# A change to a kernel

A Trainium2 kernel in raw Bass. Each change is traced through the code before it is run; then its result is given, and at the end why.

## The inputs

From the reference program:

~~~python
D_MODEL = 1024
BATCH = 1
SEQ = 512
DEPTH = 1
MLSTM_HEADS = 4
MLSTM_HEAD_DIM = D_MODEL // 8
MLSTM_WIDTH = MLSTM_HEADS * MLSTM_HEAD_DIM
HGRN_HEADS = 4
HGRN_HEAD_DIM = D_MODEL // 8
HGRN_WIDTH = HGRN_HEADS * HGRN_HEAD_DIM
MIX_WIDTH = MLSTM_WIDTH + HGRN_WIDTH
CONV_WIDTH = 4
MLSTM_CHUNK = 64
HGRN_CHUNK = 16
D_FF = ((8 * D_MODEL // 3 + 255) // 256) * 256
FFN_RESIDUAL_WEIGHT = 0.5
EPS = 1e-6
N_MOD = 9
M_NEG = -1e30
PROJ_SPLITS = [MLSTM_WIDTH, MLSTM_WIDTH, MLSTM_WIDTH, MLSTM_WIDTH, 2 * MLSTM_HEADS,
               HGRN_WIDTH, HGRN_WIDTH, HGRN_WIDTH, HGRN_WIDTH]
PROJ_WIDTH = sum(PROJ_SPLITS)
PROJ_IDX = list(np.cumsum(PROJ_SPLITS)[:-1])
DEPTH_2 = 2
GRID_W = 64
N_MIXERS = 2
NA_HEADS = 16
NA_HEAD_DIM = D_MODEL // NA_HEADS
NA_KH = 8
NA_KW = 16
DA_HEADS = 8
DA_HEAD_DIM = D_MODEL // (2 * DA_HEADS)
Q_BLOCK = 128
T5_BUCKETS = 32
T5_MAX_DIST = 128
D_FF_2 = 2816
CONV_WIDTH_2 = 3
PLE_DIM = 256
N_NORMS = 5
N_A_LAYERS = (DEPTH_2 + 1) // 2
def setup_inputs(seed=0):
    out = dict(first_inputs(seed))
    for name, value in second_inputs(seed + 1).items():
        if name != "x":
            out[name + "_2"] = value
    return out
def setup_inputs(seed=0):
    import zlib
    import numpy as np
    out = dict(_drawn_inputs(seed))
    spreads = {}
    factors = {'ffn1_pre_g': 4.535,
     'ffn1_post_g': 5.387,
     'mlstm_conv_b': 37.939,
     'hgrn_norm_g': 13.445,
     'ffn2_pre_g': 4.961,
     'ffn2_post_g': 6.058,
     't5_table_2': 8.0,
     'ffn_conv_b_2': 3.868,
     'mlstm_norm_g': 4.097,
     'da_subln_g_2': 7.377,
     'hgrn_lb_logits': 3.153}
    for name, (base, spread) in spreads.items():
        noise = np.random.default_rng([zlib.crc32(name.encode()), seed]).standard_normal(out[name].shape)
        drawn = base * np.exp(spread * noise) if base else spread * noise
        out[name] = __import__('jax').numpy.asarray(drawn.astype(out[name].dtype))
    for name, factor in factors.items():
        out[name] = (out[name] * factor).astype(out[name].dtype)
    return out
~~~

## The kernel

This version passes the check below. Parts that the changes do not touch are left out, as marked.

~~~python
from contextlib import ExitStack
import numpy as np
import concourse.bass as bass
from concourse import mybir
F32 = mybir.dt.float32
F32R = mybir.dt.float32r
U8 = mybir.dt.uint8
ALU = mybir.AluOpType
ACT = mybir.ActivationFunctionType
P = 128
D = 1024
S = 512
KT = D // P
F = 2816
FT = F // P
UC = 256
UNIT = KT * UC
J = F // UC
# ... lines 19 to 25 stand in the diff
BIG = 1e30
LAMBDA_INIT = 0.8 - 0.6 * float(np.exp(-0.3))
BIAS_ROW = 1024
LEVELS = 9
CHUNKS = ((0, 8), (8, 8), (16, 6))
VECS = (("c", 8), ("ada_b", 72), ("ffn1_pre", 8), ("ffn1_post", 8), ("mix_pre", 8), ("mix_post", 8),
        ("ffn2_pre", 8), ("ffn2_post", 8), ("conv_w", 32), ("conv_b", 8), ("mnorm", 4), ("hnorm", 4),
        ("lb", 8), ("norm_g", 80), ("subln", 1), ("fconv_w", 132), ("fconv_b", 44))
VOFF = {}
_at = 0
for _name, _n in VECS:
    VOFF[_name] = _at
    _at += _n
NVEC = _at
class Steps:
    def __init__(self, eng, sem):
        self.eng, self.sem, self.n, self.reg, self.k = eng, sem, 0, None, 0
    def step(self, ins):
        ins.then_inc(self.sem, 1)
        self.n += 1
    def wait(self):
        self.eng.wait_ge(self.sem, self.n if self.reg is None else self.reg * self.k + self.n)
    def do(self, ins):
        self.step(ins)
        self.wait()
# ... lines 51 to 56 left out
def build(nc, A, out):
    ctx = ExitStack()
    with ctx:
        def sb(name, shape, dt=F32, where=ctx):
            return where.enter_context(nc.sbuf_tensor(name, shape, dt))
        def sem(name):
            return ctx.enter_context(nc.semaphore(name))
# ... lines 64 to 69 stand in the diff
        wh = sb("wh", [P, 2, UNIT], F32R)
        wl = sb("wl", [P, 2, UNIT], F32R)
        A2 = sb("tmpA", [P, 2, S])
        B2 = sb("tmpB", [P, 2, S + 4])
        C2 = sb("tmpC", [P, 2, S])
        acc = sb("acc", [P, S])
        R = sb("rstd", [P, S])
        vec = sb("vec", [P, NVEC])
        small = sb("small", [64, 8])
# ... lines 79 to 84 stand in the diff
        coef = sb("coef", [P, 6, KT])
# ... lines 86 to 91 stand in the diff
        with ExitStack() as c:
# ... lines 93 to 102 stand in the diff
            mo = sb("mo", [P, NH, S], F32, c)
            hq = sb("hq", [P, NH, S], F32, c)
            hk = sb("hk", [P, NH, S], F32, c)
            hf = sb("hf", [P, NH, S], F32, c)
            hv = sb("hv", [P, TT, S], F32, c)
            hg = sb("hg", [P, NH, S], F32, c)
# ... lines 109 to 130 left out
        G = [ctx.enter_context(nc.psum_tensor(f"G{i}", [P, S], F32)) for i in range(4)]
        X = [ctx.enter_context(nc.psum_tensor(f"X{i}", [P, S], F32)) for i in range(4)]
        loaded = [sem("loaded0"), sem("loaded1")]
        ada_done = sem("ada_done")
        hi = sem("hi")
        lo = sem("lo")
# ... lines 137 to 156 stand in the diff
        gate_out = sem("gate_out")
        up_out = sem("up_out")
        hidh_ready = sem("hidh_ready")
# ... lines 160 to 174 left out
        wexp = sem("wexp")
        wdiag = sem("wdiag")
# ... lines 177 to 183 left out
        lv_m = sem("lv_m")
        lv_p = sem("lv_p")
        lv_c = sem("lv_c")
# ... lines 187 to 193 stand in the diff
        o_ready = sem("o_ready")
        att_s = sem("att_s")
        att_m = sem("att_m")
# ... lines 197 to 208 left out
        dve_sem = sem("dve_steps")
# ... lines 210 to 215 left out
        units = []
# ... lines 217 to 230 left out
        for layer in range(2):
# ... lines 232 to 248 left out
        def unit_dma(n):
            name, i = units[n]
            slot = raw[:, n % 2, :]
# ... lines 252 to 273 left out
        NORMS = ["pre", "post", "pre", "post", "pre", "post"] + ["pre", "post", "pre", "post", "pre"] * 2
        PRE = [NORMS[:e].count("pre") for e in range(len(NORMS))]
        POST = [NORMS[:e].count("post") for e in range(len(NORMS))]
        def pre_scale(e):
            if e < 6:
                i = PRE[e]
                return coef[:, i, :], mod[:, 24 * i:24 * i + 8]
            layer, w = divmod(e - 6, 5)
            at = VOFF["norm_g"] + (layer * 5 + w) * 8
            return vec[:, at:at + 8], None
# ... lines 284 to 301 left out
        def raw3(s):
            return raw[:, s, :].rearrange("p (k n) -> p k n", n=UC)
# ... lines 304 to 309 left out
        def head_bank(x):
            return G[2] if x < 2 * NH else G[x % 2]
        def OHI(x):
            return x + 1 if x < 2 * NH else x + 17
        rows_dram = nc.dram_tensor("t5_rows", (8, BIAS_ROW), F32, kind="Internal").ap()
        block = ctx.enter_context(nc.Block())
        @block.sync
        def _(sp):
# ... lines 318 to 334 stand in the diff
                dst, src = unit_dma(n)
                sp.dma_start(dst, src).then_inc(loaded[n % 2], 16)
            n = 0
            while n < NU:
# ... lines 339 to 349 stand in the diff
                    n += 1
            sp.wait_ge(h_ready, H_END)
            sp.dma_start(out.rearrange("(k p) t -> p k t", p=P), h[:, :, :]).then_inc(out_sem, 16)
            sp.wait_ge(out_sem, 16)
# ... lines 354 to 359 stand in the diff
                for k in range(KT):
# ... lines 361 to 386 stand in the diff
                if layer == 1:
                    pool.wait_ge(rows_out, 16)
                pool.wait_ge(done, DONE(UB[f"qkv{layer}"] - 1))
                for b in range(heads):
                    n = first + b
                    if b >= 2:
# ... lines 393 to 421 stand in the diff
            vecs, consts = A["vecs"], A["consts"]
            act.dma_start(vec[:, :], vecs).then_inc(consts_in, 16)
            act.dma_start(small[:, :], A["small"]).then_inc(consts_in, 16)
            act.dma_start(cst[:, :], consts).then_inc(consts_in, 16)
            act.dma_start(A2[:, :, :], A["levels"].rearrange("p (a s) -> p a s", a=2)).then_inc(consts_in, 16)
            act.dma_start(onehot[:, :], A["onehot"]).then_inc(consts_in, 16)
            act.dma_start(t5[:, :], A["t5_table_2"]).then_inc(consts_in, 16)
            act.dma_start(h[:, :, :], A["xT"].rearrange("(k p) t -> p k t", p=P)).then_inc(x_in, 16)
            act.wait_ge(consts_in, 96)
            nc.scalar.activation(silc[:, :], vec[:, VOFF["c"]:VOFF["c"] + KT], ACT.Silu).then_inc(setup_act, 1)
# ... lines 432 to 448 stand in the diff
                n = KT * e + k
# ... lines 450 to 463 stand in the diff
                for k in range(KT):
                    act.wait_ge(h_ready, h_base(e) + k + 1)
                    if next_squares:
                        square(e + 1, k, h[:, k, :])
            def product_out(e, q, n, yo):
                act.wait_ge(done, DONE(n))
                for i in range(2):
                    nc.scalar.activation(yo[:, 2 * q + i, :], G[2 * (q % 2) + i][:, :], ACT.Copy)\
                        .then_inc(yo_ready, 1)
                act.wait_ge(yo_ready, KT * POST[e] + 2 * q + 2)
                for i in range(2):
                    square(e, 2 * q + i, yo[:, 2 * q + i, :])
# ... lines 476 to 482 stand in the diff
                            if i == 0:
                                act.wait_ge(conv_ready, j * 2 + (FT * (f - 2) + 2))
                            x = nc.scalar.activation(B2[:, i, 1:S + 1], G[i][:, :], ACT.Copy)
                        else:
                            if i == 0:
# ... lines 488 to 494 stand in the diff
                            act.wait_ge(conv_ready, j * 2 + (FT * (f - 2) + i + 3))
                            b = vec[:, VOFF["fconv_b"] + FT * (f - 2):VOFF["fconv_b"] + FT * (f - 1)]
                            nc.scalar.activation(A2[:, i, :], C2[:, i, :], ACT.Gelu_apprx_tanh,
                                                 bias=b[:, bass.ds(j * 2 + i, 1)]).then_inc(sg_ready, 1)
                    act.wait_ge(up_out, j + (J * f + 2))
# ... lines 500 to 508 left out
            def product(name, e, yo):
                for i in range(4):
                    n = UB[name] + i
                    split_hi(n + 1, (n + 1) % 2)
                    product_out(e, i, n, yo)
# ... lines 514 to 521 stand in the diff
            def mix():
                u = UB["mix"]
                nconv = 0
                for i, (kind, half) in enumerate(MIX):
# ... lines 526 to 529 left out
                    act.wait_ge(done, DONE(n))
                    bank = G[2 * (i % 2):2 * (i % 2) + 2]
                    for t in range(2):
                        c = 2 * half + t
                        if kind in "qk":
                            if nconv + t >= 2:
                                act.wait_ge(mconv, nconv + t - 1)
                            nc.scalar.activation(B2[:, t, 3:S + 3], bank[t][:, :], ACT.Copy).then_inc(evac, 1)
                        elif kind in ("v", "hi"):
                            dst = (mv if kind == "v" else hv)[:, 2 * t:2 * t + 2, half * UC:(half + 1) * UC]
                            nc.scalar.activation(dst, bank[t][:, :].rearrange("p (a c) -> p a c", a=2),
                                                 ACT.Copy).then_inc(evac, 1)
# ... lines 542 to 544 left out
                        else:
                            dst, fn = {"hf": (hk, ACT.Sigmoid), "hq": (hq, ACT.Silu), "mo": (mo, ACT.Sigmoid),
                                       "hg": (hg, ACT.Silu)}[kind]
                            nc.scalar.activation(dst[:, c, :], bank[t][:, :], fn).then_inc(evac, 1)
                    if kind in "qk":
                        for t in range(2):
# ... lines 551 to 553 left out
                            nc.scalar.activation(mqk[:, tile, :], C2[:, t, :], ACT.Silu, bias=b).then_inc(msilu, 1)
# ... lines 555 to 558 left out
                nc.scalar.activation(C2[0:4, 1, :], C2[0:4, 1, :], ACT.Ln, bias=1.0).then_inc(row_l, 1)
                for t in range(NH):
                    act.wait_ge(fg_ready, t + 1)
                    nc.scalar.activation(hf[:, t, :], hf[:, t, :], ACT.Ln).then_inc(ln_ready, 1)
                for x in range(NH):
                    for j in range(TT):
# ... lines 565 to 569 left out
                        nc.scalar.activation(C2[:, n % 2, 0:w], B2[:, n % 2, 0:w], ACT.Exp, scale=-1.0)\
                            .then_inc(wexp, 1)
# ... lines 572 to 574 left out
                    nc.scalar.activation(B2[:, 1, 0:S], G[1][:, :], ACT.Abs).then_inc(em_ready, 1)
                    head_norm(x)
                    head_hi(x, x, x)
                for x in range(NH):
                    for i in range(1, LEVELS + 1):
# ... lines 580 to 587 left out
                        nc.scalar.activation(ex[:, :, 1, :], d[:, :, 1, :], ACT.Exp).then_inc(lv_e, 1)
                    head_norm(NH + x)
                    head_hi(NH + x, NH + x, NH + x)
            def qkv(layer):
                name = f"qkv{layer}"
                for i in range(12):
                    n = UB[name] + i
                    split_hi(n + 1, (n + 1) % 2)
                    act.wait_ge(done, DONE(n))
                    for t in range(2):
                        bank = G[2 * (i % 2) + t]
# ... lines 599 to 601 left out
                        elif i < 8:
                            nc.scalar.activation(ak[:, 2 * (i - 4) + t, :], bank[:, :], ACT.Copy).then_inc(evac, 1)
# ... lines 604 to 628 left out
            def na_hi(x):
                r = 64 * (x % 2)
                act.wait_ge(att_o, x + 1)
                nc.scalar.activation(yh[r:r + 64, x // 2, :], G[x % 2][r:r + 64, :], ACT.Copy).then_inc(o_hi, 1)
# ... lines 633 to 645 left out
            def ple(layer, e):
# ... lines 647 to 649 left out
                nc.scalar.activation(ph[:, :, :], p32[:, :, :], ACT.Copy).then_inc(ph_ready, 1)
                name = f"gate{layer}"
                for i in range(4):
                    n = UB[name] + i
                    split_hi(n + 1, (n + 1) % 2)
                    act.wait_ge(done, DONE(n))
# ... lines 656 to 658 left out
                if UB[f"proj{layer}"] + 1 < NU:
                    n = UB[f"proj{layer}"] + 1
                    split_hi(n, n % 2)
                    for k in range(KT):
                        act.wait_ge(h_ready, h_base(e) + k + 1)
                        square(e + 1, k, h[:, k, :])
# ... lines 665 to 675 stand in the diff
            post(3, True)
            pre(4)
            ffn(1, 5)
            post(5, True)
# ... lines 680 to 695 left out
        def _(dve):
# ... lines 697 to 703 left out
            nc.vector.tensor_tensor(lamc[0:64, 1:2], small[:, 2:3], small[:, 3:4], ALU.mult).then_inc(setup_dve, 1)
            dve.wait_ge(setup_act, 2)
            st.do(nc.vector.tensor_tensor(lbc[:, 1, :], lbv[:, 0:4], lbv[:, 4:8], ALU.add))
            st.do(nc.vector.reciprocal(lbc[:, 2, :], lbc[:, 1, :]))
            st.step(nc.vector.tensor_tensor(lbc[:, 0, :], lbv[:, 0:4], lbc[:, 2, :], ALU.mult))
            st.do(nc.vector.tensor_tensor(lbc[:, 1, :], lbv[:, 4:8], lbc[:, 2, :], ALU.mult))
            dve.wait_ge(setup_act, 3)
            st.do(nc.vector.tensor_tensor(lamc[:, 2:3], lamc[:, 1:2], lamc[:, 0:1], ALU.subtract))
# ... lines 712 to 742 stand in the diff
                        .then_inc(y_ready, 1)
# ... lines 744 to 756 stand in the diff
                    nc.vector.scalar_tensor_tensor(h[:, k, :], A2[:, k % 2, :], c[:, k:k + 1], h[:, k, :],
                                                   ALU.mult, ALU.add).then_inc(h_ready, 1)
            def ffn(f):
                u, conv, tb = UB[f"ffn{f}"], f >= 2, FT * f
                if conv:
                    dve.wait_ge(y_ready, KT * (PRE[E_PRE[f"ffn{f}"]] + 1))
# ... lines 763 to 769 left out
                with dve.Fori(0, J) as j:
                    st.enter(j, 4 if conv else 0)
                    split_lo(u + 1, (u + 1) % 2, j)
                    if conv:
                        dve.wait_ge(gate_out, j + (J * f + 2))
# ... lines 775 to 783 left out
                    dve.wait_ge(done, j * 2 + DONE(u + 1))
                    for i in range(2):
                        if conv:
                            dve.wait_ge(sg_ready, j * 2 + (FT * (f - 2) + i + 1))
                        elif i == 0:
                            dve.wait_ge(gate_out, j + (J * f + 2))
# ... lines 790 to 798 left out
                for s in range(12):
                    n = u + 2 * J + s + 1
                    split_lo(n, n % 2)
            def product(name):
                for i in range(4):
                    n = UB[name] + i + 1
# ... lines 805 to 813 stand in the diff
                else:
                    st.do(nc.vector.scalar_tensor_tensor(o, o, gain, R[:, :], ALU.mult, ALU.mult))
                    nc.vector.tensor_tensor(o, o, gate, ALU.mult).then_inc(ho2_ready, 1)
# ... lines 817 to 822 left out
            def mix():
                u, ev = UB["mix"], EV["mix"]
                dve.wait_ge(y_ready, KT * (PRE[2] + 1))
# ... lines 826 to 851 left out
                nc.vector.tensor_scalar(xf, xf, small[0:4, 5:6], None, ALU.add).then_inc(row_x, 1)
# ... lines 853 to 870 left out
                nc.vector.tensor_copy(uT[:, :], X[1][:, 0:TT * NH]).then_inc(uT_ready, 1)
                dve.wait_ge(uT_ready, 1)
                for x in range(NH):
                    for j in range(TT):
# ... lines 875 to 877 left out
                        if n >= 2:
                            dve.wait_ge(wexp, n - 1)
# ... lines 880 to 883 left out
                        dve.wait_ge(wdiag, n + 1)
# ... lines 885 to 897 left out
                for x in range(NH):
                    dve.wait_ge(ln_ready, x + 1)
                    if x:
                        dve.wait_ge(nd_mm, NH + x)
# ... lines 902 to 905 left out
                    def copy_level(i):
                        n = (LEVELS + 1) * x + i
                        dve.wait_ge(lv_p, n + 1)
                        bank = X[2 + n % 2]
# ... lines 910 to 944 left out
                    nc.vector.tensor_copy(A2[:, x % 2, :], G[0][:, :]).then_inc(ho_ready, 1)
                    g = vec[:, VOFF["hnorm"] + x:VOFF["hnorm"] + x + 1]
                    head_norm(NH + x, g, hg[:, x, :], NH + x)
            def bias(b):
                dve.wait_ge(flip_mm, b + 1)
                for i, w in ((0, 512), (1, NAB - 512)):
                    dst = nbias[:, b % 2, 512 * i:512 * i + w]
                    src = G[2 + i][:, 0:w]
                    if b < 16:
                        ins = nc.vector.tensor_tensor(
# ... lines 955 to 960 left out
            def add_bias(n, band, qt):
# ... lines 962 to 967 left out
                nc.vector.tensor_tensor_reduce(out=pb[:, s, :], in0=X[n % 2][:, :], in1=nbias[:, band % 2, c:c + S],
                                               scale=1.0, scalar=3.0e38, op0=ALU.add, op1=ALU.min,
# ... lines 970 to 994 left out
            def attend_da():
                dve.wait_ge(evac, EV["qkv1"] + 24)
                for step in range(32 + 5):
# ... lines 998 to 1005 left out
                    if 0 <= t < 32:
# ... lines 1007 to 1013 left out
                        nc.vector.scalar_tensor_tensor(pb[:, s, :], pb[:, s + 1, :], sm[:, 17 + s:18 + s],
                                                       pb[:, s, :], ALU.mult, ALU.add).then_inc(att_p, 1)
                    if step >= 8 and step % 4 == 0:
                        x = (step - 8) // 4
                        dve.wait_ge(att_o, 16 + x + 1)
                        nc.vector.tensor_copy(A2[:, x % 2, :], G[x % 2][:, :]).then_inc(ho_ready, 1)
# ... lines 1020 to 1024 left out
            def ple(layer, e):
# ... lines 1026 to 1034 left out
                for t in range(KT):
                    if t % 2 == 0:
                        dve.wait_ge(done, DONE(u) - 3 + t // 2)
                    nc.vector.tensor_tensor(A2[:, t % 2, :], G[t % 4][:, :], pgate[:, t, :], ALU.mult)\
                        .then_inc(pj, 1)
                    dve.wait_ge(pj, KT * layer + t + 1)
                    nc.vector.tensor_tensor(h[:, t, :], h[:, t, :], A2[:, t % 2, :], ALU.add).then_inc(h_ready, 1)
                if u + 1 < NU:
                    split_lo(u + 1, (u + 1) % 2)
# ... lines 1044 to 1049 stand in the diff
            product("mixo")
            post(3, yo_mix)
            pre(4)
            ffn(1)
            post(5, yo_ffn)
            e = 6
            for layer in range(2):
# ... lines 1057 to 1063 left out
                post(e + 1, yo_att)
                pre(e + 2)
                ffn(2 + layer)
                post(e + 3, yo_ffn)
                ple(layer, e + 4)
                e += 5
# ... lines 1070 to 1094 stand in the diff
                for i, (w, x) in enumerate(((slot_h, xh), (slot_l, xh), (slot_h, xl))):
                    a, b = (x, w) if swap else (w, x)
# ... lines 1097 to 1123 stand in the diff
                    q, (k0, kn) = s // 3, CHUNKS[s % 3]
                    weights_in(n)
                    if s % 3 == 0 and q >= 2:
                        pe.wait_ge(yo_ready, KT * POST[e + 1] + 2 * (q - 2) + 2)
# ... lines 1128 to 1132 left out
                    ins.then_inc(done, 1)
            def product(name, e, o_count):
                pe.wait_ge(o_ready, o_count)
                for i in range(4):
                    n = UB[name] + i
                    weights_in(n)
                    if i >= 2:
                        pe.wait_ge(yo_ready, KT * POST[e] + 2 * (i - 2) + 2)
                    unit_mm(n, n % 2, G[2 * (i % 2):2 * (i % 2) + 2]).then_inc(done, 1)
# ... lines 1142 to 1148 left out
            def head_stat(x):
                pe.wait_ge(hsq, x + 1)
                nc.tensor.matmul(head_bank(x)[:, :], onesH[:, :], C2[:, 0, :], start=True, stop=True)\
                    .then_inc(hmm, 1)
            def mix():
                ev = EV["mix"]
                for i, (kind, half) in enumerate(MIX):
# ... lines 1156 to 1168 left out
                    ins.then_inc(done, 1)
# ... lines 1170 to 1176 left out
                pe.wait_ge(msilu, 2 * NH)
                for x in range(NH):
# ... lines 1179 to 1181 left out
                    nc.tensor.matmul(X[1][:, :], sel, pair[0:4, 0, :], start=True, stop=True).then_inc(mb_mm, 1)
# ... lines 1183 to 1201 left out
                    pe.wait_ge(warg, TT * (x + 1))
                    nc.tensor.matmul(X[1][:, :], sel, pair[0:4, 1, :], start=True, stop=True).then_inc(mt_mm, 1)
                    head_stat(x)
                for x in range(NH):
                    pe.wait_ge(fg_ready, x + 1)
                    for i in range(LEVELS + 1):
                        n = (LEVELS + 1) * x + i
                        bank = X[2 + n % 2]
# ... lines 1210 to 1243 left out
            def qkv(layer, e):
                ev = EV[f"qkv{layer}"]
                for i in range(12):
# ... lines 1247 to 1255 left out
                    ins.then_inc(done, 1)
# ... lines 1257 to 1316 left out
            def ple(layer, e):
                stat(e)
                ev = EV[f"gate{layer}"]
                for i in range(4):
# ... lines 1321 to 1324 left out
                    unit_mm(n, n % 2, G[2 * (i % 2):2 * (i % 2) + 2], KT * PRE[e] if i == 0 else None)\
                        .then_inc(done, 1)
# ... lines 1327 to 1330 left out
                for t in range(KT):
                    if t >= 4:
                        pe.wait_ge(pj, KT * layer + t - 3)
                    for k in range(2):
                        c = slice(k * D + t * P, k * D + (t + 1) * P)
                        ins = passes(G[t % 4][:, :], wh[:, n % 2, c], wl[:, n % 2, c], ph[:, k, :], pl[:, k, :],
                                     k == 0, k == 1)
# ... lines 1338 to 1343 stand in the diff
            mix()
            product("mixo", 3, 8)
# ... lines 1346 to 1380 left out
def _constants():
# ... lines 1382 to 1384 left out
    col, key = np.arange(P)[:, None] % 64, np.arange(64)[None, :]
# ... lines 1386 to 1432 left out
~~~

## The check

Each version is built for the chip and then run in the instruction-level simulator with its race detector on. The run must end, and the outputs must be finite and agree with the reference within bounds. A version can fail by a data race, a semaphore race, a deadlock, NaN or inf, wrong values, a read of memory that it has not written, or a refusal by the build. The simulator fills memory that was never written with NaN and refuses most reads of bytes that still belong to an earlier tile. The race detector takes semaphore waits and drains, with what follows from them, as order. Queue order serves between TensorE's matmuls and transposes, except in the row-tile case below; on another engine it does not order a compute instruction's write after an earlier compute instruction's read, whatever the distance. It also counts as data races, when nothing orders them, two engines on one PSUM bank and 32-partition quadrant, reads included; two matmuls from different row tiles of one tiling mode into one bank and quadrant; and two Pool instructions in which different Q7 cores both read or both write the same 16 partitions, the cores being counted from each operand's start partition. A wait on an engine's compute instruction covers its earlier compute instructions. Most reads of SBUF or PSUM bytes last written under another tensor's name are refused, padding included.

## Change 1, to the kernel above

~~~diff
--- before.py
+++ after.py
@@ -19,7 +19,10 @@
 TT = S // P
 NH = 4
 N_MOD = 9
-ADA_PAIRS = N_MOD * D // UC // 2
+ADA_UNITS = N_MOD * D // UC
+ADA_UP = ADA_UNITS - 2 * (F // UC)
+ADA_A = 3
+ADA_FIRST = 8
 EPS = 1e-6
 DH = 128
 NAB = 14 * 64
@@ -64,6 +67,10 @@
         h = sb("h", [P, KT, S])
         with ExitStack() as c:
             yo_ffn = sb("yo_ffn", [P, KT, S], F32, c)
+        with ExitStack() as c:
+            ada_a = sb("ada_a", [P, ADA_A, UNIT], F32, c)
+            onehot = sb("onehot", [32, BIAS_ROW], F32, c)
+            t5rows = sb("t5rows", [8, BIAS_ROW], F32, c)
         yh = sb("yh", [P, KT, S], F32R)
         yl = sb("yl", [P, KT, S], F32R)
         raw = sb("raw", [P, 2, UNIT])
@@ -79,6 +86,7 @@
         cst = sb("cst", [P, 320])
         lev = sb("lev", [P, 8, P], U8)
         ones = sb("ones", [P, P])
+        eps = sb("eps", [P, 1])
         onesD = sb("onesD", [P, P])
         onesH = sb("onesH", [P, P])
         mod = sb("mod", [P, N_MOD * KT])
@@ -86,6 +94,8 @@
         lbc = sb("lbc", [P, 3, NH])
         sm = sb("sm", [P, 32])
         lamc = sb("lamc", [P, 4])
+        t5 = sb("t5", [32, 8])
+        silc = sb("silc", [P, KT])
         ident = cst[:, 0:P]
         flip = cst[:, P:2 * P]
         namask = cst[:, 2 * P:2 * P + 64]
@@ -93,10 +103,7 @@
             hidh = sb("hidh", [P, FT, S], F32R, c)
             hidl = sb("hidl", [P, FT, S], F32R, c)
         with ExitStack() as c:
-            onehot = sb("onehot", [32, BIAS_ROW], F32, c)
-            t5 = sb("t5", [32, 8], F32, c)
-            t5rows = sb("t5rows", [8, BIAS_ROW], F32, c)
-            silc = sb("silc", [P, KT], F32, c)
+            ada_b = sb("ada_b", [P, ADA_UP - ADA_A, UNIT], F32, c)
         with ExitStack() as c:
             mqk = sb("mqk", [P, 2 * NH, S], F32, c)
             mv = sb("mv", [P, TT, S], F32, c)
@@ -137,20 +144,20 @@
         done = sem("done")
         consts_in = sem("consts_in")
         x_in = sem("x_in")
+        ada_in = [sem(f"ada_in{i}") for i in range(ADA_UP)]
         fcols_in = sem("fcols_in")
         memset_done = sem("memset_done")
         setup_act = sem("setup_act")
         setup_dve = sem("setup_dve")
         setup_pe = sem("setup_pe")
+        coef_ready = sem("coef_ready")
         rows_out = sem("rows_out")
         sq_ready = sem("sq_ready")
         sq_acc = sem("sq_acc")
         stat_mm = sem("stat_mm")
-        var_ready = sem("var_ready")
         rstd_ready = sem("rstd_ready")
         h_ready = sem("h_ready")
         t_ready = sem("t_ready")
-        y32_ready = sem("y32_ready")
         yh_ready = sem("yh_ready")
         y_ready = sem("y_ready")
         yo_ready = sem("yo_ready")
@@ -187,7 +194,6 @@
         ho_ready = sem("ho_ready")
         hsq = sem("hsq")
         hmm = sem("hmm")
-        hvar = sem("hvar")
         hrs = sem("hrs")
         ho2_ready = sem("ho2_ready")
         o_hi = sem("o_hi")
@@ -318,17 +324,19 @@
             ada = A["ada_w"][0].rearrange("(k p) n -> p k n", p=P)
             def slot(s):
                 return raw[:, s, :].rearrange("p (k n) -> p k n", n=UC)
-            for s in range(2):
-                sp.dma_start(slot(s), ada[:, :, s * UC:(s + 1) * UC]).then_inc(loaded[s], 16)
-            with sp.Fori(1, ADA_PAIRS) as i:
-                for s in range(2):
-                    sp.wait_ge(ada_done, i * 2 + (s - 1))
-                    sp.dma_start(slot(s), ada[:, :, bass.ds(i * (2 * UC) + s * UC, UC)]).then_inc(loaded[s], 16)
+            for i in range(ADA_UP):
+                place = ada_a[:, i, :] if i < ADA_A else ada_b[:, i - ADA_A, :]
+                sp.dma_start(place.rearrange("p (k n) -> p k n", n=UC), ada[:, :, i * UC:(i + 1) * UC])\
+                    .then_inc(ada_in[i], 16)
+            def load_ada(j, s):
+                sp.wait_ge(lo, j * 2 + (s + 1))
+                sp.dma_start(slot(s), ada[:, :, bass.ds(j * (2 * UC) + (ADA_UP + s) * UC, UC)])\
+                    .then_inc(loaded[s], 16)
             def load(n):
-                if n < 2:
-                    sp.wait_ge(ada_done, 2 * ADA_PAIRS - 1 + n)
-                else:
+                if n >= 2:
                     sp.wait_ge(lo, n - 1)
+                if units[n] in (("ffn0", 2 * J), ("ffn0", 2 * J + 1)):
+                    sp.wait_ge(ada_done, ADA_UNITS - 1 + n % 2)
                 if units[n] == ("mix", GATE_UNIT):
                     sp.dma_start(slot(n % 2)[:, :, 32:36], cols(W["w_in"], MIX_COL["if"] + 4, 4))\
                         .then_inc(fcols_in, 16)
@@ -339,11 +347,20 @@
                 name, i = units[n]
                 if name.startswith("ffn") and i == 2:
                     f, u = int(name[3:]), UB[name]
+                    if f == 0:
+                        for s in range(2):
+                            load_ada(0, s)
                     with sp.Fori(1, J) as j:
                         for s in range(2):
-                            sp.wait_ge(lo, j * 2 + (u + s - 1))
+                            if f == 0:
+                                sp.wait_ge(ada_done, j * 2 + (ADA_UP + s - 1))
+                            else:
+                                sp.wait_ge(lo, j * 2 + (u + s - 1))
                             src = (GATE, UP)[s][f](j * UC)
                             sp.dma_start(slot((u + s) % 2), src).then_inc(loaded[(u + s) % 2], 16)
+                        if f == 0:
+                            for s in range(2):
+                                load_ada(j, s)
                     n += 2 * J - 2
                 else:
                     load(n)
@@ -354,6 +371,7 @@
         @block.gpsimd
         def _(pool):
             nc.gpsimd.memset(ones[:, :], 1.0).then_inc(memset_done, 1)
+            nc.gpsimd.memset(eps[:, :], EPS).then_inc(memset_done, 1)
             nc.gpsimd.memset(onesD[:, :], 1.0 / D).then_inc(memset_done, 1)
             nc.gpsimd.memset(onesH[:, :], 1.0 / DH).then_inc(memset_done, 1)
             def add_squares(e):
@@ -361,26 +379,13 @@
                     n = KT * e + k
                     pool.wait_ge(sq_ready, n + 1)
                     if k == 0:
-                        if e:
-                            pool.wait_ge(stat_mm, e)
+                        if POST[e]:
+                            pool.wait_ge(stat_mm, POST[e])
                         nc.gpsimd.tensor_copy(acc[:, :], C2[:, n % 2, :]).then_inc(sq_acc, 1)
                     else:
                         pool.wait_ge(sq_acc, n)
                         nc.gpsimd.tensor_tensor(acc[:, :], acc[:, :], C2[:, n % 2, :], ALU.add)\
                             .then_inc(sq_acc, 1)
-            def scale_shift(e):
-                scale, bias = pre_scale(e)
-                for k in range(KT):
-                    n = KT * PRE[e] + k
-                    pool.wait_ge(t_ready, n + 1)
-                    if n >= 2:
-                        pool.wait_ge(y_ready, n - 1)
-                    if bias is None:
-                        nc.gpsimd.tensor_scalar(B2[:, k % 2, 0:S], A2[:, k % 2, :], scale[:, k:k + 1], None,
-                                                ALU.mult).then_inc(y32_ready, 1)
-                    else:
-                        nc.gpsimd.tensor_scalar(B2[:, k % 2, 0:S], A2[:, k % 2, :], scale[:, k:k + 1],
-                                                bias[:, k:k + 1], ALU.mult, ALU.add).then_inc(y32_ready, 1)
             def bands(layer):
                 heads, first = (16, 0) if layer == 0 else (8, 16)
                 table = A["rpb_band"] if layer == 0 else rows_dram
@@ -393,29 +398,17 @@
                         pool.wait_ge(flip_mm, n - 1)
                     src = bass.AP(table.tensor, table.offset + b * BIAS_ROW, [[1, P], [1, NAB]])
                     pool.dma_start(hank[:, n % 2, :], src).then_inc(hank_in[n % 2], 16)
-            e = 0
-            for name in ("ffn0", "mix", "ffn1"):
-                add_squares(e)
-                scale_shift(e)
-                if name == "mix":
-                    for n in range(NH * TT):
-                        pool.wait_ge(wexp, n + 1)
-                        w = C2[:, n % 2, 0:P]
-                        nc.gpsimd.affine_select(out=w, in_=w, compare_op=ALU.is_ge, fill=0.0, base=0,
-                                                pattern=[[1, P]], channel_multiplier=-1).then_inc(wdiag, 1)
-                add_squares(e + 1)
-                e += 2
-            for layer in range(2):
-                add_squares(e)
-                scale_shift(e)
-                bands(layer)
-                add_squares(e + 1)
-                add_squares(e + 2)
-                scale_shift(e + 2)
-                add_squares(e + 3)
-                add_squares(e + 4)
-                scale_shift(e + 4)
-                e += 5
+            for e, norm in enumerate(NORMS):
+                if norm == "post":
+                    if e == 3:
+                        for n in range(NH * TT):
+                            pool.wait_ge(wexp, n + 1)
+                            w = C2[:, n % 2, 0:P]
+                            nc.gpsimd.affine_select(out=w, in_=w, compare_op=ALU.is_ge, fill=0.0, base=0,
+                                                    pattern=[[1, P]], channel_multiplier=-1).then_inc(wdiag, 1)
+                    if e in (7, 12):
+                        bands((e - 7) // 5)
+                    add_squares(e)
         @block.scalar
         def _(act):
             st = Steps(act, act_sem)
@@ -432,17 +425,20 @@
             nc.scalar.activation(lev[:, :, :].rearrange("p (a l) s -> p a (l s)", a=2), A2[:, :, :], ACT.Copy)
             act.wait_ge(setup_pe, 2)
             for i in range(2):
-                st.step(nc.scalar.activation(t5rows[:, i * S:(i + 1) * S], X[1 + i][0:8, :], ACT.Copy))
+                st.step(nc.scalar.activation(t5rows[:, i * S:(i + 1) * S], X[2 + i][0:8, :], ACT.Copy))
             st.wait()
             act.dma_start(rows_dram, t5rows[:, :]).then_inc(rows_out, 16)
             act.wait_ge(setup_dve, 1)
             lbv = vec[:, VOFF["lb"]:VOFF["lb"] + 8]
             nc.scalar.activation(lbv, lbv, ACT.Exp).then_inc(setup_act, 1)
             act.wait_ge(setup_pe, 3)
-            nc.scalar.activation(lamc[:, 0:2], X[3][:, 0:2], ACT.Exp).then_inc(setup_act, 1)
+            nc.scalar.activation(lamc[:, 0:2], G[3][:, 0:2], ACT.Exp).then_inc(setup_act, 1)
             act.wait_ge(rows_out, 16)
-            def split_hi(n, slot, jj=0):
-                act.wait_ge(loaded[slot], jj * 16 + 16 * (ADA_PAIRS + n // 2 + 1))
+            def split_hi(n, slot, jj=0, ahead=False):
+                if ahead:
+                    act.wait_ge(loaded[slot], jj * 32 + 16 * (2 * (n // 2) + 1))
+                else:
+                    act.wait_ge(loaded[slot], jj * 16 + 16 * (J + n // 2 + 1))
                 act.wait_ge(done, jj * 2 + DONE(n - 2))
                 nc.scalar.activation(wh[:, slot, :], raw[:, slot, :], ACT.Copy).then_inc(hi, 1)
             def square(e, k, src):
@@ -450,14 +446,26 @@
                 if n >= 2:
                     act.wait_ge(sq_acc, n - 1)
                 nc.scalar.activation(C2[:, n % 2, :], src, ACT.Square).then_inc(sq_ready, 1)
+            def rsqrt(bank):
+                st.do(nc.scalar.activation(R[:, :], bank[:, :], ACT.Ln, bias=eps[:, 0:1]))
+                return nc.scalar.activation(R[:, :], R[:, :], ACT.Exp, scale=-0.5)
             def root(e):
-                act.wait_ge(var_ready, e + 1)
-                nc.scalar.activation(R[:, :], R[:, :], ACT.Sqrt).then_inc(rstd_ready, 1)
+                if NORMS[e] == "pre":
+                    act.wait_ge(sq_acc, KT * (e + 1))
+                else:
+                    act.wait_ge(stat_mm, POST[e] + 1)
+                rsqrt(X[0]).then_inc(rstd_ready, 1)
             def pre(e):
+                scale, bias = pre_scale(e)
                 root(e)
                 for k in range(KT):
                     n = KT * PRE[e] + k
-                    act.wait_ge(y32_ready, n + 1)
+                    act.wait_ge(t_ready, n + 1)
+                    if n >= 2:
+                        act.wait_ge(y_ready, n - 1)
+                    b = 0.0 if bias is None else bias[:, k:k + 1]
+                    st.do(nc.scalar.activation(B2[:, k % 2, 0:S], A2[:, k % 2, :], ACT.Identity,
+                                               scale=scale[:, k:k + 1], bias=b))
                     nc.scalar.activation(yh[:, k, :], B2[:, k % 2, 0:S], ACT.Copy).then_inc(yh_ready, 1)
             def post(e, next_squares):
                 root(e)
@@ -476,7 +484,7 @@
             def ffn(f, e):
                 u, conv, tb = UB[f"ffn{f}"], f >= 2, FT * f
                 with act.Fori(0, J) as j:
-                    split_hi(u + 1, (u + 1) % 2, j)
+                    split_hi(u + 1, (u + 1) % 2, j, f == 0)
                     act.wait_ge(done, j * 2 + DONE(u))
                     for i in range(2):
                         if conv:
@@ -488,7 +496,7 @@
                                 act.wait_ge(hid_ready, j * 2 + (tb + 1))
                             x = nc.scalar.activation(A2[:, i, :], G[i][:, :], ACT.Silu)
                     x.then_inc(gate_out, 1)
-                    split_hi(u + 2, u % 2, j)
+                    split_hi(u + 2, u % 2, j, f == 0)
                     if conv:
                         act.wait_ge(hid_ready, j * 2 + (tb + 1))
                         for i in range(2):
@@ -514,8 +522,8 @@
             def head_norm(x):
                 act.wait_ge(ho_ready, x + 1)
                 nc.scalar.activation(C2[:, 0, :], A2[:, x % 2, :], ACT.Square).then_inc(hsq, 1)
-                act.wait_ge(hvar, x + 1)
-                nc.scalar.activation(R[:, :], R[:, :], ACT.Sqrt).then_inc(hrs, 1)
+                act.wait_ge(hmm, x + 1)
+                rsqrt(head_bank(x)).then_inc(hrs, 1)
             def head_hi(x, tile, count):
                 act.wait_ge(ho2_ready, x + 1)
                 nc.scalar.activation(yh[:, tile, :], A2[:, x % 2, :], ACT.Copy).then_inc(o_hi, 1)
@@ -665,11 +673,13 @@
             act.wait_ge(x_in, 16)
             for k in range(KT):
                 square(0, k, h[:, k, :])
-            act.wait_ge(loaded[0], 16 * (ADA_PAIRS + 1))
+            act.wait_ge(loaded[0], 16)
             nc.scalar.activation(wh[:, 0, :], raw[:, 0, :], ACT.Copy).then_inc(hi, 1)
+            act.wait_ge(coef_ready, 1)
             pre(0)
             ffn(0, 1)
             post(1, True)
+            act.wait_ge(coef_ready, 3)
             pre(2)
             mix()
             product("mixo", 3, yo_mix)
@@ -712,31 +722,28 @@
             st.do(nc.vector.tensor_scalar(lamc[:, 2:3], lamc[:, 2:3], -LAMBDA_INIT, None, ALU.add))
             st.do(nc.vector.tensor_scalar(lamc[:, 3:4], vec[:, VOFF["subln"]:VOFF["subln"] + 1],
                                           1.0 - LAMBDA_INIT, None, ALU.mult))
-            dve.wait_ge(ada_done, 2 * ADA_PAIRS)
             ab = vec[:, VOFF["ada_b"]:VOFF["ada_b"] + 72]
-            st.do(nc.vector.tensor_tensor(mod[:, :], G[0][:, 0:72], ab, ALU.add))
             for i, first in enumerate((gate_out, up_out, hid_ready)):
                 nc.vector.memset(sm[:, 24 + i:25 + i], 0.0).then_inc(first, 1)
-            pre_g = ("ffn1_pre", "mix_pre", "ffn2_pre")
-            post_g = ("ffn1_post", "mix_post", "ffn2_post")
-            for i in range(3):
-                g = vec[:, VOFF[pre_g[i]]:VOFF[pre_g[i]] + 8]
-                st.step(nc.vector.scalar_tensor_tensor(coef[:, i, :], mod[:, 24 * i + 8:24 * i + 16], 1.0, g,
-                                                       ALU.add, ALU.mult))
-                g = vec[:, VOFF[post_g[i]]:VOFF[post_g[i]] + 8]
-                st.do(nc.vector.scalar_tensor_tensor(coef[:, 3 + i, :], mod[:, 24 * i + 16:24 * i + 24],
-                                                     (0.5, 1.0, 0.5)[i], g, ALU.mult, ALU.mult))
+            def modulation(first, last):
+                st.do(nc.vector.tensor_tensor(mod[:, first:last], X[1][:, first:last], ab[:, first:last], ALU.add))
+            def pre_coef(i):
+                g = VOFF[("ffn1_pre", "mix_pre", "ffn2_pre")[i]]
+                return nc.vector.scalar_tensor_tensor(coef[:, i, :], mod[:, 24 * i + 8:24 * i + 16], 1.0,
+                                                      vec[:, g:g + 8], ALU.add, ALU.mult)
+            def post_coef(i):
+                g = VOFF[("ffn1_post", "mix_post", "ffn2_post")[i]]
+                return nc.vector.scalar_tensor_tensor(coef[:, 3 + i, :], mod[:, 24 * i + 16:24 * i + 24],
+                                                      (0.5, 1.0, 0.5)[i], vec[:, g:g + 8], ALU.mult, ALU.mult)
+            dve.wait_ge(ada_done, ADA_FIRST)
+            modulation(0, 2 * ADA_FIRST)
+            pre_coef(0).then_inc(coef_ready, 1)
             def split_lo(n, slot, jj=0):
                 dve.wait_ge(hi, jj * 2 + n + 1)
                 nc.vector.tensor_tensor(wl[:, slot, :], raw[:, slot, :], f32(wh[:, slot, :]), ALU.subtract)\
                     .then_inc(lo, 1)
-            def variance(e):
-                dve.wait_ge(stat_mm, e + 1)
-                st.do(nc.vector.tensor_scalar(R[:, :], X[0][:, :], EPS, None, ALU.add))
-                nc.vector.reciprocal(R[:, :], R[:, :]).then_inc(var_ready, 1)
+            def pre(e):
                 dve.wait_ge(rstd_ready, e + 1)
-            def pre(e):
-                variance(e)
                 def low(k):
                     dve.wait_ge(yh_ready, KT * PRE[e] + k + 1)
                     nc.vector.tensor_tensor(yl[:, k, :], B2[:, k % 2, 0:S], f32(yh[:, k, :]), ALU.subtract)\
@@ -744,13 +751,13 @@
                 for k in range(KT):
                     n = KT * PRE[e] + k
                     if n >= 2:
-                        dve.wait_ge(y32_ready, n - 1)
+                        dve.wait_ge(yh_ready, n - 1)
                     nc.vector.tensor_tensor(A2[:, k % 2, :], h[:, k, :], R[:, :], ALU.mult).then_inc(t_ready, 1)
                     if k:
                         low(k - 1)
                 low(KT - 1)
             def post(e, yo):
-                variance(e)
+                dve.wait_ge(rstd_ready, e + 1)
                 c = post_scale(e)
                 for k in range(KT):
                     st.do(nc.vector.tensor_tensor(A2[:, k % 2, :], yo[:, k, :], R[:, :], ALU.mult))
@@ -805,9 +812,6 @@
                     split_lo(n, n % 2)
             def head_norm(x, gain, gate, tile):
                 o = A2[:, x % 2, :]
-                dve.wait_ge(hmm, x + 1)
-                st.do(nc.vector.tensor_scalar(R[:, :], head_bank(x)[:, :], EPS, None, ALU.add))
-                nc.vector.reciprocal(R[:, :], R[:, :]).then_inc(hvar, 1)
                 dve.wait_ge(hrs, x + 1)
                 if gate is None:
                     nc.vector.scalar_tensor_tensor(o, o, gain, R[:, :], ALU.mult, ALU.mult).then_inc(ho2_ready, 1)
@@ -1044,6 +1048,12 @@
             split_lo(0, 0)
             pre(0)
             ffn(0)
+            dve.wait_ge(ada_done, ADA_UNITS)
+            modulation(2 * ADA_FIRST, N_MOD * KT)
+            for i in range(3):
+                st.do(post_coef(i))
+            for i in (1, 2):
+                pre_coef(i).then_inc(coef_ready, 1)
             post(1, yo_ffn)
             pre(2)
             mix()
@@ -1070,25 +1080,27 @@
         @block.tensor
         def _(pe):
             pe.wait_ge(consts_in, 96)
-            pe.wait_ge(memset_done, 3)
+            pe.wait_ge(memset_done, 4)
             pe.wait_ge(setup_act, 1)
-            with pe.Fori(0, ADA_PAIRS) as i:
-                for s in range(2):
-                    pe.wait_ge(loaded[s], i * 16 + 16)
-                    for t in range(2):
-                        for k in range(KT):
-                            x = nc.tensor.matmul(G[0][:, bass.ds(i * 4 + (2 * s + t), 1)],
-                                                 raw3(s)[:, k, t * P:(t + 1) * P], silc[:, k:k + 1],
-                                                 start=k == 0, stop=k == KT - 1)
-                    x.then_inc(ada_done, 1)
+            def modulate(w, col):
+                for t in range(2):
+                    for k in range(KT):
+                        x = nc.tensor.matmul(X[1][:, bass.ds(col + t, 1)], w[:, k * UC + t * P:k * UC + (t + 1) * P],
+                                             silc[:, k:k + 1], start=k == 0, stop=k == KT - 1)
+                x.then_inc(ada_done, 1)
             for i in range(2):
-                nc.tensor.matmul(X[1 + i][0:8, :], t5[:, :], onehot[:, i * S:(i + 1) * S], start=True, stop=True)\
+                nc.tensor.matmul(X[2 + i][0:8, :], t5[:, :], onehot[:, i * S:(i + 1) * S], start=True, stop=True)\
                     .then_inc(setup_pe, 1)
             pe.wait_ge(setup_dve, 2)
-            nc.tensor.matmul(X[3][:, 0:2], ones[0:64, :], lamc[0:64, 0:2], start=True, stop=True)\
+            nc.tensor.matmul(G[3][:, 0:2], ones[0:64, :], lamc[0:64, 0:2], start=True, stop=True)\
                 .then_inc(setup_pe, 1)
             pe.wait_ge(setup_act, 3)
-            nc.tensor.matmul(X[3][:, 0:2], ones[0:64, :], ones[0:64, 0:2], start=True, stop=True).then_inc(done, 1)
+            def modulate_ahead(first, last):
+                for i in range(first, last):
+                    pe.wait_ge(ada_in[i], 16)
+                    modulate(ada_a[:, i, :] if i < ADA_A else ada_b[:, i - ADA_A, :], 2 * i)
+            modulate_ahead(0, ADA_FIRST)
+            nc.tensor.matmul(G[3][:, 0:2], ones[0:64, :], ones[0:64, 0:2], start=True, stop=True).then_inc(done, 1)
             def weights_in(n, jj=0):
                 pe.wait_ge(lo, jj * 2 + n + 1)
             def passes(bank, slot_h, slot_l, xh, xl, first, last, swap=False):
@@ -1097,27 +1109,38 @@
                     ins = nc.tensor.matmul(bank, a, b, start=first and i == 0, stop=last and i == 2)
                 return ins
             def stat(e):
-                pe.wait_ge(sq_acc, KT * (e + 1))
-                nc.tensor.matmul(X[0][:, :], onesD[:, :], acc[:, :], start=True, stop=True).then_inc(stat_mm, 1)
+                if NORMS[e] == "post":
+                    pe.wait_ge(sq_acc, KT * (e + 1))
+                    nc.tensor.matmul(X[0][:, :], onesD[:, :], acc[:, :], start=True, stop=True)\
+                        .then_inc(stat_mm, 1)
+                    return
+                for k in range(KT):
+                    n = KT * e + k
+                    pe.wait_ge(sq_ready, n + 1)
+                    nc.tensor.matmul(X[0][:, :], onesD[:, :], C2[:, n % 2, :], start=k == 0, stop=k == KT - 1)\
+                        .then_inc(sq_acc, 1)
             def unit_mm(n, slot, banks, y_wait=None):
-                for t in range(2):
-                    for k in range(KT):
-                        if y_wait is not None and t == 0:
-                            pe.wait_ge(y_ready, y_wait + k + 1)
+                for k in range(KT):
+                    if y_wait is not None:
+                        pe.wait_ge(y_ready, y_wait + k + 1)
+                    for t in range(2):
                         c = slice(t * P, (t + 1) * P)
                         ins = passes(banks[t][:, :], wh3(slot)[:, k, c], wl3(slot)[:, k, c], yh[:, k, :],
                                      yl[:, k, :], k == 0, k == KT - 1)
                 return ins
             def ffn(f, e):
                 u = UB[f"ffn{f}"]
-                pe.wait_ge(y_ready, KT * (PRE[e] + 1))
                 with pe.Fori(0, J) as j:
                     weights_in(u, j)
                     pe.wait_ge(gate_out, j + (J * f + 1))
-                    unit_mm(0, u % 2, G[0:2]).then_inc(done, 1)
+                    unit_mm(0, u % 2, G[0:2], KT * PRE[e]).then_inc(done, 1)
                     weights_in(u + 1, j)
                     pe.wait_ge(up_out, j + (J * f + 1))
                     unit_mm(0, (u + 1) % 2, G[2:4]).then_inc(done, 1)
+                    if f == 0:
+                        for s in range(2):
+                            pe.wait_ge(loaded[s], j * 32 + 32)
+                            modulate(raw[:, s, :], j * 4 + 2 * (ADA_UP + s))
                 pe.wait_ge(hid_ready, FT * (f + 1) + 1)
                 for s in range(12):
                     n = u + 2 * J + s
@@ -1338,6 +1361,8 @@
                     if t % 2:
                         ins.then_inc(done, 1)
             stat(0)
+            pe.wait_ge(coef_ready, 1)
+            modulate_ahead(ADA_FIRST, ADA_UP)
             ffn(0, 0)
             stat(1)
             stat(2)
~~~

### Trace

1. Hunks in order.
- Constants: `ADA_UNITS` = 36, `J` = 11, `ADA_UP` = 14, `ADA_A` = 3, `ADA_FIRST` = 8.
- A scoped block `ada_a` (24 KiB), `onehot`, `t5rows` precedes `yh`, `yl`. `eps`, `t5`, `silc` become permanent. `ada_b` has 11 units.
- Semaphores: 14 `ada_in` and `coef_ready` are added; `var_ready`, `y32_ready`, `hvar` go.
- SP: 14 early loads; the other 22 ada units pass through `raw` inside ffn0.
- Pool: `eps` memset, no `scale_shift`, squares for post norms only.
- ACT: t5 from X[2], X[3], lambda from G[3], new `loaded` counts, `rsqrt` by Ln and Exp, scale and shift, `coef_ready` waits.
- DVE: modulation from X[1] in two parts, no variance code.
- PE: `modulate` into X[1], pre statistics from `C2`, k-outer `unit_mm`.

2. Aliases. The closed scope frees its 32 KiB, so `ada_a`, `onehot` and `t5rows` can lie under `yh` and `yl`. Can `pre(0)` overwrite them early? Units 0 to 2 and `onehot` are read on PE before the eighth `ada_done`. DVE waits `ada_done` ≥ 8 and raises `coef_ready`; ACT waits `coef_ready, 1` before `pre(0)`. `t5rows` is closed by `act.wait_ge(rows_out, 16)`, and `yl` follows `yh_ready`. `ada_b` is 11 × 8192 = 90112 bytes, equal to `hidh` plus `hidl`. Its last read is `modulate_ahead(8, 14)`, ahead of `ffn(0, 0)` on PE. The lines that write `hidh` are left out; the printed `done` and `up_out` waits ahead of them cover earlier PE work.

3. Space. `h`, `yh`, `yl`, `raw`, `wh`, `wl` take 98304 bytes; `A2`, `B2`, `C2`, `acc`, `R` take 16416. `vec` (441 values, 1764) and the small tensors give 6308, and the three new ones 68. With 90112 the sum is 211208. The Trainium skill, SBUF — State Buffer, gives about 208 KiB usable. About 1,600 bytes remain before alignment. The other scoped blocks are partly left out and shift by only 68 bytes before alignment.

4. `loaded` counts, with ffn0 at u = 0, as `split_lo(0, 0)` and `lo, j * 2 + (s + 1)` imply. Each slot receives unit, ada, unit, ada, so weight trip j lands at 32j + 16 and ada trip j at 32j + 32.
- `split_hi(1, 1, j, True)` waits 32j + 16: 16, 176 at j = 5, 336 at j = 10.
- `split_hi(2, 0, j, True)` waits 32j + 48: 48 for the gate of trip 1, 368 at j = 10 for unit 22, the 23rd load.
- Unit 23 waits 16 × (11 + 11 + 1) = 368, also the 23rd load.
- PE waits 32j + 32.

Are two DMAs ever in flight on one semaphore, or is `raw` overwritten early? `load_ada` waits `lo` ≥ 2j + s + 1, which follows `hi` and the previous load. The weight load waits `ada_done` ≥ 2j + 13 + s: 15 and 16 at j = 1, the two modulations of trip 0. Units 22 and 23 wait 35 and 36, those of trip 10. Each load is held behind the last reader of its slot.

5. Cycle in ffn0? ACT blocks in `split_hi(u + 2)` until gate j + 1 lands, which needs modulation (j, 0). That needs the up matmul of trip j: `lo` ≥ 2j + 2, raised at the head of the DVE trip after ACT's earlier `split_hi(u + 1)`, and `up_out` ≥ j + 1 from the trip before. SP issues both `load_ada(j, ·)` before gate j + 1. Every dependency points backward.

6. X[1]. Columns are 2i + t for i < 14, then 4j + 28 + 2s + t, ending at 71; the source column (14 + 2j + s) × 256 matches. Each group opens with `start=True` and closes before the next; per the Trainium skill, PSUM — Partial Sum Buffer, that clears bits and keeps data. Does DVE's read of columns 0 to 15 collide with PE? `pe.wait_ge(coef_ready, 1)` holds unit 8 back. The second read waits `ada_done` ≥ 36, and the mixer's writes to X[1] follow `pre(2)`. Columns 0 to 15 are the shift and scale that `pre(0)` needs. `post_coef` runs under `st.do` before `post(1)`, and `coef_ready, 3` guards `pre(2)` and `pre(4)`. The dummy matmul on G[3] follows `setup_act, 3`, the Exp that read it.

7. `sq_acc` now has two writers, PE and Pool. Can their increments mix? A post norm's first square comes after ACT's `root` waited `sq_acc` ≥ 8(e + 1). A pre norm's first square after a post comes after `stat_mm`, which waited the full Pool count. From e = 10 to 11 PE raises both. `stat_mm` counts post norms only: Pool waits `POST[e]`, ACT waits `POST[e] + 1`. At e = 1 that is none and 1; at e = 3, 1 and 2. The counts agree.

8. X[0] and `C2`. `stat` for a pre norm writes X[0] after `sq_ready` ≥ 8e + 1, and that square follows the previous Ln, completed under `st.do`. Square n waits `sq_acc` ≥ n − 1, the matmul or Pool instruction that read its slot. Can ACT stall on PE? `stat(0)` needs only `setup_act, 3` and the loads; `stat(2)` directly follows `stat(1)`. In `ple` the projection loop waits `pj` from DVE, not the squares. `eps` reaches ACT through `memset_done, 4` on PE and `sq_acc`.

9. `R` is now written by ACT. Readers in DVE `pre` are covered by ACT's `t_ready` waits, readers in `post` by its `h_ready` waits. In `head_norm`, `ho_ready` comes from a DVE instruction later than the previous head's read. The head bank is read after `hmm`; the next `head_stat` waits `hsq`, raised after that Ln. The DA waits for reuse of G[x % 2] are left out; any DVE instruction after `dve.wait_ge(hrs, x + 1)` covers ACT's read. The value exp(−0.5 ln(v + eps)) has a positive argument and stays finite.

10. `pre`. The Identity writes `B2` slot k % 2 after `y_ready` ≥ n − 1, which is `low(k − 2)` and so also covers the ACT copy that read the slot. `st.do` orders the copy into `yh`. DVE rewrites `A2` after `yh_ready` ≥ n − 1. `low(k − 2)` is issued right after product k − 1, so it needs nothing from ACT step k. Scale and bias are `[128,1]` SBUF pointers, which the Trainium skill, ScalarE: Activation LUTs, lists as legal.

11. `unit_mm` interleaves two groups in two different banks, each with its own first flag. The removed `y_ready` wait returns per k as `y_wait + k + 1`, ending at 8(PRE + 1).

12. No fault was found on the printed lines. The riskiest new access is the ada load into `raw` between weight units, closed by `sp.wait_ge(lo, j * 2 + (s + 1))` and `sp.wait_ge(ada_done, j * 2 + (ADA_UP + s - 1))`. The remaining risk lies in the thin SBUF margin and the omitted attention waits. The version is expected to pass.

Verdict before the run: it passes the check (chance of passing: 82 in 100).

### Result

The version passed the check.

## Why change 1 passed

A near version failed with a data race:

~~~text
PsumBankConflict: PSUM bank conflict (core 0): PE WRITE(X1) and the earlier DVE READ(X1) both use PSUM bank 5, partitions 0-31, and nothing orders them: the earlier instruction is DVE instruction #16 and engine PE is only synchronized with DVE instructions through #5.
Prior Instruction I-3242 : DVE TensorTensor wait:S[ada_done]>=8 out=[dt.float32@mod_set:[[72, 128], [1, 16]]] in=[dt.float32@X1_set:[[512, 128], [1, 16]], dt.float32@vec_set+8:[[441, 128], [1, 16]]] op=AluOpType.add  update:S[dve_steps]++1
[cut]
~~~

From that version to this one:

~~~diff
--- before.py
+++ after.py
@@ -1362,4 +1362,5 @@
                         ins.then_inc(done, 1)
             stat(0)
+            pe.wait_ge(coef_ready, 1)
             modulate_ahead(ADA_FIRST, ADA_UP)
             ffn(0, 0)
~~~

The weakest place is X[1]. The change makes PE fill its 72 columns in three phases (units 0 to 7, units 8 to 13, then 22 units inside ffn0), while DVE reads columns 0 to 15 early in `modulation(0, 2 * ADA_FIRST)`.

`dve.wait_ge(ada_done, ADA_FIRST)` orders that read after the first 8 units only. `modulate_ahead(ADA_FIRST, ADA_UP)` then writes columns 16 to 27 of the same bank. The columns are disjoint, but the Trainium skill, PSUM — Partial Sum Buffer, states that two engines on one bank and quadrant collide even at different addresses; the check counts the same.

The near version lacked `pe.wait_ge(coef_ready, 1)`. Its message names that pair: `PE WRITE(X1)` against I-3242, which waits `ada_done` ≥ 8, reads 16 columns of `X1` and writes `mod`. PE was synchronized with DVE only through #5, likely by `setup_dve`, and the read is #16. The PE instruction is cut from the message; it is likely the first matmul of unit 8.

With the line in place, `coef_ready` comes from `pre_coef(0)`, issued after `st.do` saw the read complete, so PE's write follows the read. The second read waits `ada_done` ≥ 36, after the last modulation. Behaviour on a chip: not run.

The trace in hindsight. Step 6 decided it: "`pe.wait_ge(coef_ready, 1)` holds unit 8 back" is the line whose absence gave the bank conflict. Step 12 ranked the ada loads into `raw` as riskiest; the near run failed at X[1] instead.

The `loaded` counts 336, 368 and 368, the last column 71 and 90112 bytes recount.

Steps 2 and 9 rested on left-out lines (the `hidh` writers, the DA bank waits), step 3 on left-out shapes and scopes, step 4 on u = 0 inferred. The result settles the space margin and the attention waits for the build and simulator.

To carry over. When a change lets DVE read part of a PSUM bank before PE has finished filling it, find the PE wait on that read ahead of the next matmul into the bank; disjoint columns of one bank and quadrant do not separate the two engines.
